# A change to a kernel

A Trainium2 kernel in raw Bass. Each change is traced through the code before it is run; then its result is given, and at the end why.

## The inputs

From the reference program:

~~~python
D_MODEL = 1024
BATCH = 1
SEQ = 256
DEPTH = 2
DEC_BATCH = 1
DEC_SEQ = 512
PAST_LEN = 128
GRID_W = 64
N_MIXERS = 2
EXPAND = 2
BRANCH_WIDTH = EXPAND * D_MODEL
SSD_HEAD_DIM = 64
SSD_HEADS = BRANCH_WIDTH // SSD_HEAD_DIM
SSD_GROUPS = 4
SSD_STATE = 128
SSD_CONV = 5
SSD_CHUNK = 128
SSD_CONV_DIM = BRANCH_WIDTH + 2 * SSD_GROUPS * SSD_STATE
NA_HEAD_DIM = 64
NA_HEADS = BRANCH_WIDTH // NA_HEAD_DIM
NA_KH = 8
NA_KW = 16
MEM_TOKENS = 256
MEM_HEADS = 4
MEM_HEAD_DIM = D_MODEL // MEM_HEADS
MEM_WIDTH = MEM_HEADS * MEM_HEAD_DIM
MIX_WIDTH = BRANCH_WIDTH + MEM_WIDTH
SSD_IN = MIX_WIDTH + SSD_CONV_DIM + 2 * SSD_HEADS + MEM_WIDTH
NA_IN = MIX_WIDTH + 3 * BRANCH_WIDTH + MEM_WIDTH
N_SSD_LAYERS = (DEPTH + 1) // 2
N_NA_LAYERS = DEPTH // 2
EPS = 1e-6
kernel_name = 'hybrid_ssd_natten_memory_encoder'
_drawn_inputs = setup_inputs
def setup_inputs(seed: int = 0) -> dict:
    key = jax.random.key(seed)
    ks = jax.random.split(key, 20)
    f32 = jnp.float32
    def nrm(k, shape, scale):
        return jax.random.normal(k, shape, f32) * scale
    def dt_bias(k):
        dt = jnp.exp(jax.random.uniform(k, (N_SSD_LAYERS, SSD_HEADS), f32,
                                        np.log(1e-3), np.log(1e-1)))
        return dt + jnp.log(-jnp.expm1(-dt))
    def a_log(k):
        return jnp.log(jax.random.uniform(k, (N_SSD_LAYERS, SSD_HEADS), f32, 1.0, 16.0))
    return {
        'x_prompt': nrm(ks[0], (BATCH, SEQ, D_MODEL), 1.0),
        'x_sample': nrm(ks[1], (DEC_BATCH, DEC_SEQ, D_MODEL), 1.0),
        'mem_prompt': nrm(ks[2], (BATCH, MEM_TOKENS, D_MODEL), 1.0),
        'mem_sample': nrm(ks[3], (DEC_BATCH, MEM_TOKENS, D_MODEL), 1.0),
        'pre_g': 1.0 + nrm(ks[4], (DEPTH, D_MODEL), 0.02),
        'post_g': 1.0 + nrm(ks[5], (DEPTH, D_MODEL), 0.02),
        'mem_g': 1.0 + nrm(ks[6], (DEPTH, D_MODEL), 0.02),
        'w_mem_kv': nrm(ks[7], (DEPTH, D_MODEL, 2 * MEM_WIDTH), D_MODEL ** -0.5),
        'w_out': nrm(ks[8], (DEPTH, MIX_WIDTH, D_MODEL), MIX_WIDTH ** -0.5),
        'ssd_w_in': nrm(ks[9], (N_SSD_LAYERS, D_MODEL, SSD_IN), D_MODEL ** -0.5),
        'ssd_conv_w': nrm(ks[10], (N_SSD_LAYERS, SSD_CONV, SSD_CONV_DIM), SSD_CONV ** -0.5),
        'ssd_conv_b': nrm(ks[11], (N_SSD_LAYERS, SSD_CONV_DIM), 0.02),
        'ssd_dt_bias_f': dt_bias(ks[12]),
        'ssd_dt_bias_b': dt_bias(ks[13]),
        'ssd_a_log_f': a_log(ks[14]),
        'ssd_a_log_b': a_log(ks[15]),
        'ssd_d': 1.0 + nrm(ks[16], (N_SSD_LAYERS, SSD_HEADS), 0.02),
        'ssd_norm_g': 1.0 + nrm(ks[17], (N_SSD_LAYERS, BRANCH_WIDTH), 0.02),
        'na_w_in': nrm(ks[18], (N_NA_LAYERS, D_MODEL, NA_IN), D_MODEL ** -0.5),
        'na_rpb': nrm(ks[19], (N_NA_LAYERS, NA_HEADS, 2 * NA_KH - 1, 2 * NA_KW - 1), 0.1),
    }
def setup_inputs(seed=0):
    import zlib
    import numpy as np
    out = dict(_drawn_inputs(seed))
    spreads = {}
    factors = {'mem_g': 8.0, 'ssd_d': 14.027, 'ssd_norm_g': 8.413, 'na_rpb': 22.668}
    for name, (base, spread) in spreads.items():
        noise = np.random.default_rng([zlib.crc32(name.encode()), seed]).standard_normal(out[name].shape)
        drawn = base * np.exp(spread * noise) if base else spread * noise
        out[name] = jnp.asarray(drawn.astype(out[name].dtype))
    for name, factor in factors.items():
        out[name] = (out[name] * factor).astype(out[name].dtype)
    return out
~~~

## The kernel

This version passes the check below. Parts that the changes do not touch are left out, as marked.

~~~python
from contextlib import ExitStack
import concourse.bass as bass
from concourse import mybir
P = 128
D = 1024
KC = D // P
NP_, NS = 256, 512
T = NP_ + NS
NT = T // P
MIX = 3072
INNER = 2048
CONV = 3072
HEADS = 32
PAIRS = HEADS // 2
# ... lines 15 to 18 left out
AXX = mybir.AxisListType.X
NEG = -1e30
SPAN = [(0, NP_), (NP_, T)]
S_XBC, S_DT, S_Q = MIX, MIX + CONV, MIX + CONV + 2 * HEADS
N_Q, N_K, N_V, N_QM = MIX, MIX + INNER, MIX + 2 * INNER, MIX + 3 * INNER
class Count:
# ... lines 25 to 27 left out
        self.at, self.per, self.base = self.k, per, i * per
# ... lines 29 to 34 left out
    def value(self):
        return self.base + self.k
class Chain:
    def __init__(self, eng, sem, start=0):
        self.eng, self.sem, self.n = eng, sem, Count(start)
    def add(self, ins):
        ins.then_inc(self.sem, 1)
        self.n.next()
        return self.n.value
    def wait(self, value=None):
        self.eng.wait_ge(self.sem, self.n.value if value is None else value)
    def link(self, ins):
        self.add(ins)
        self.wait()
def encoder_kernel(nc, x_prompt, x_sample, mem_prompt, mem_sample, pre_g, post_g, mem_g, w_mem_kv, w_out,
# ... lines 50 to 52 left out
    with ctx:
        ctx.enter_context(nc.allow_non_contiguous_dma(reason="small constants"))
        def sb(name, shape, dt=F32):
# ... lines 56 to 63 left out
        ident, mask_u, mask_l, ones = (sb(n, [P, P]) for n in ("ident", "mask_u", "mask_l", "ones"))
        eps = sb("eps", [P, 1])
        rssd = sb("rssd", [P, NT])
        NR = 25032
        R = sb("R", [P, NR])
        bank = [ctx.enter_context(nc.psum_tensor(f"bank{i}", [P, 512], F32)) for i in range(8)]
        DB, A = bank[0:2], bank[2:8]
# ... lines 71 to 95 left out
        half_done, dense_free = sem("half_done"), sem("dense_free")
        out_done, out_added = sem("out_done"), sem("out_added")
        mix_ready = sem("mix_ready")
        passed = sem("passed")
        dve_c, act_c, pool_c = sem("dve_c"), sem("act_c"), sem("pool_c")
        U = {k: Count() for k in ("sp", "pool", "pe", "act", "dve")}
        HF, HD = ({k: Count() for k in ("pe", "act", "dve")} for _ in range(2))
        OF, OD = ({k: Count() for k in ("pe", "dve", "sp")} for _ in range(2))
        MX = {k: Count() for k in ("pe", "dve")}
# ... lines 105 to 109 left out
        def load_unit(sp, src, dims):
            s = U["sp"].k % 2
            dst = Wraw[:, s, :].rearrange("p (k c) -> p k c", k=dims)
# ... lines 113 to 122 left out
        def split_unit(pool):
            u, c = U["pool"], CH["pool"]
            s = u.k % 2
            pool.wait_ge(raw_landed[s], u.base * 8 + 16 * (u.k // 2 + 1))
            pool.wait_ge(unit_done, u.value + 1)
            settle(pool)
            pool.tensor_scalar(Wh[:, s, :], Wraw[:, s, :], 1.0, 1.0, ALU.mult, ALU.mult).then_inc(pool_c, 1)
            c.next()
            pool.wait_ge(pool_c, c.value)
            pool.tensor_tensor(Wl[:, s, :], Wraw[:, s, :], Wh[:, s, :].bitcast(F32), ALU.subtract)\
                .then_inc(w_ready, 1)
            u.next()
        def settle(eng):
            eng.sem_inc(passed, 1)
        def pe_dense(pe, spans=SPAN, units=1):
            u, h, hd = U["pe"], HF["pe"], HD["pe"]
            s = u.k % 2
            pe.wait_ge(w_ready, u.value + 3)
            wh = Wh[:, s, :].rearrange("p (k c) -> p k c", k=KC)
            wl = Wl[:, s, :].rearrange("p (k c) -> p k c", k=KC)
            for t0, t1 in spans:
                pe.wait_ge(dense_free, h.value + 1)
                for k in range(KC):
                    for i, (w, x) in enumerate(((wh, Hh), (wh, Hl), (wl, Hh))):
                        mm = pe.matmul(DB[h.k % 2][:, 0:t1 - t0], w[:, k, :], x[:, k, t0:t1],
                                       start=(k == 0 and i == 0), stop=(k == KC - 1 and i == 2))
                h.next()
                if t1 == spans[-1][1]:
                    mm.then_inc(unit_done, units)
                else:
                    mm.then_inc(half_done, 1)
# ... lines 154 to 162 stand in the diff
                else:
                    for _ in range(units):
                        u.next()
                    act.wait_ge(unit_done, u.value + 2)
                fn(DB[h.k % 2]).then_inc(dense_free, 1)
                h.next()
        def take_spans(act, dst, func=ACT.Copy, scale=1.0):
            act_take(act, [lambda b: act.activation(dst[:, 0:NP_], b[:, 0:NP_], func, scale=scale),
                           lambda b: act.activation(dst[:, NP_:T], b[:, 0:NS], func, scale=scale)])
        def pe_out(pe):
            u, o, od, m = U["pe"], OF["pe"], OD["pe"], MX["pe"]
            m.next()
            pe.wait_ge(mix_ready, m.value)
            for half in range(2):
                s = u.k % 2
                pe.wait_ge(w_ready, u.value + 3)
                wh = Wh[:, s, :].rearrange("p (k c) -> p k c", k=2)
                wl = Wl[:, s, :].rearrange("p (k c) -> p k c", k=2)
                for i in range(NT):
                    pe.wait_ge(out_added, o.value + 1)
                    for k in range(2):
                        for j, (x, w) in enumerate(((Mh, wh), (Ml, wh), (Mh, wl))):
                            mm = pe.matmul(A[4 + o.k % 2][:, :], x[:, k, i * P:(i + 1) * P], w[:, k, :],
                                           start=(k == 0 and j == 0), stop=(k == 1 and j == 2))
                    o.next()
                    if i < NT - 1:
                        mm.then_inc(out_done, 1)
                        od.next()
# ... lines 191 to 199 stand in the diff
                    if i < NT - 1:
                        od.next()
                        dve.wait_ge(out_done, od.value)
                    else:
# ... lines 204 to 209 stand in the diff
                    s.l = eng.Fori(0, trips)
                    i = s.l.__enter__()
                    for c, per in counts:
# ... lines 213 to 309 left out
        class ByColumn:
            def rows(self, i):
                return 4 if i < 2 else 8
            def __call__(self, H, k, i):
                t0, t1 = SPAN[0] if i < 2 else SPAN[1]
                r, i = (4, i) if i < 2 else (8, i - 2)
                return H[:, k, t0:t1].rearrange("p k (c r) -> p k r c", r=r)[:, :, 2 * i:2 * i + 2, :]
        def memory_phase(L):
# ... lines 318 to 356 left out
            with nc.Block() as block:
# ... lines 358 to 390 left out
                def _(act):
# ... lines 392 to 402 left out
                    with loop(act, 4, [(U["act"], 6), (HF["act"], 8), (HD["act"], 4)]) as i:
# ... lines 404 to 407 left out
                        for t in range(NT):
                            if t % 2 == 0:
                                act.wait_ge(max_ready, i * 3 + (t // 2 + 1))
                            act.activation(prob[:, t, :], A[t // 2][:, (t % 2) * 256:(t % 2 + 1) * 256], ACT.Exp,
                                           bias=nmax[:, t:t + 1], accum_out=psum_[:, t:t + 1])\
# ... lines 413 to 525 left out
        def ssd_phase():
            w_in = ssd_w_in[0]
            r = Region()
# ... lines 529 to 574 stand in the diff
                return 4 + sum((m < LAST) + group_unit(m) + 1 for m in range(n))
            def unit_index(n):
                return dense_index(n) + sum(2 * out_in(m) for m in range(n))
            def conv_index(n):
                return 3 + n + sum(group_unit(m) for m in range(n))
            def x_silu(n):
                return conv_index(n - 1) + 1 if n else 3
# ... lines 582 to 588 stand in the diff
            def evicted_z(n):
                return evicted(dense_index(n) + (n < LAST) + group_unit(n))
            def out_unit(n):
                return unit0 + unit_index(n) + (n < LAST) + group_unit(n) + 1
            with nc.Block() as block:
                @block.sync
                def _(sp):
# ... lines 596 to 603 left out
                    for h in range(2):
                        sp.dma_start(dcol[H64[h], :], ssd_d[0].rearrange("(n h) -> h n", h=2)[h:h + 1, :]
                                     .broadcast_to([64, PAIRS])).then_inc(cst[2], 16)
# ... lines 607 to 612 left out
                    load_f(sp, w_in, slice(S_DT, S_DT + P))
                    load_b(0)
                    load_c(0)
# ... lines 616 to 622 stand in the diff
                    sp.wait_ge(dt_steps, 8)
                    sp.dma_start(acs_dram, acsf[0:64, :]).then_inc(acs_stored, 16)
# ... lines 625 to 643 stand in the diff
                            sp.wait_ge(padded, 32)
                            for rr in range(15):
                                src = bass.AP(rp_dram.tensor, (14 - rr) * 80 + 31, [[1200, HEADS], [-1, 16], [1, 32]])
                                sp.dma_start(gs_dram[:, :, rr, :], src).then_inc(expanded, 16)
                        if n == 2:
                            for rr in range(7):
                                src = bass.AP(rp_dram.tensor, (10 - rr) * 80 + 31, [[1200, HEADS], [-1, 32], [1, 48]])
                                sp.dma_start(gp_dram[:, :, rr, :], src).then_inc(expanded, 16)
                    load_out(sp, 0, slice(14 * P, 16 * P))
                    sp.wait_ge(expanded, 22 * 16)
# ... lines 654 to 679 stand in the diff
                    act.activation(cw, A[0][:, 0:160], ACT.Copy).then_inc(dt_steps, 1)
                    act.wait_ge(cst[1], 64)
                    act_take(act, [lambda b: act.activation(dx[0:64, 0:NP_], b[0:64, 0:NP_], ACT.Identity,
                                                            bias=dtb[0:64, 0:1]),
                                   lambda b: act.activation(dx[0:64, NP_:T], b[0:64, 0:NS], ACT.Identity,
                                                            bias=dtb[0:64, 0:1])])
                    act.wait_ge(dense_free, evicted(0))
                    act.activation(dw[0:64, :], dx[0:64, :], ACT.Abs).then_inc(dt_steps, 1)
                    act.wait_ge(dt_steps, 2)
                    act.activation(du[0:64, :], dw[0:64, :], ACT.Exp, scale=-1.0).then_inc(dt_steps, 1)
# ... lines 690 to 696 stand in the diff
                        def part(at, to, w):
                            def take(b):
                                act.activation(raw[:, s, at:at + w], b[:, 0:w], ACT.Copy)
# ... lines 700 to 706 stand in the diff
                            o = t0 and 2
                            i = act.activation(dst[:, t0:t1], conv[:, j % 2, t0 + o:t1 + o], ACT.Silu,
                                               bias=cw[:, m + 120:m + 121])
                        i.then_inc(silu_done, 1)
                    act.wait_ge(zeroed, 1)
                    take_raw(0, 16)
# ... lines 713 to 726 stand in the diff
                        g, a = n // 4, n % 2
                        if n % 4 == 0:
                            act.wait_ge(bc_done, g + 1)
                            if n:
                                act.wait_ge(states_done, n)
# ... lines 732 to 781 stand in the diff
                            U["act"].next()
# ... lines 783 to 798 stand in the diff
                    c.add(dve.scalar_tensor_tensor(du[x64, :], dw[x64, :], -1.0, du[x64, :], ALU.add, ALU.subtract))
                    c.link(dve.reciprocal(acsf[x64, :], dw[x64, :]))
                    c.link(dve.tensor_tensor(du[x64, :], du[x64, :], acsf[x64, :], ALU.mult))
                    dve.wait_ge(dt_steps, 5)
                    c.link(dve.tensor_tensor(dl[x64, :], dl[x64, :], du[x64, :], ALU.subtract))
                    dve.scalar_tensor_tensor(dtf[x64, :], dx[x64, :], 0.0, dl[x64, :], ALU.max, ALU.add)\
                        .then_inc(dt_dve, 1)
# ... lines 806 to 841 stand in the diff
                        dve.wait_ge(hi_ready, n + 1)
                        i = dve.scalar_tensor_tensor(Ml[:, n % 2, :], y, cw[:, n + 144:n + 145],
                                                     Mh[:, n % 2, :].bitcast(F32), ALU.mult, ALU.subtract)
                        if n % 2:
                            i.then_inc(mix_ready, 1)
                        else:
                            c.link(i)
                    for n in range(PAIRS):
                        g, a = n // 4, n % 2
                        if n % 4 == 0:
                            dve.wait_ge(bc_done, g + 1)
                            for q, (c0, c1) in enumerate(((0, 2), (2, 6))):
                                b = A[q][:, 0:(c1 - c0) * P].rearrange("p (c l) -> p c l", l=P)
                                for m, dst in ((mask_u, cb_u), (mask_l, cb_l)):
                                    i = dve.tensor_tensor(dst[:, c0:c1, :], b, m[:, :].unsqueeze(1)
# ... lines 857 to 889 stand in the diff
                            for d, (dst, src, ch) in enumerate((fwd, bwd)):
                                for h in range(2):
# ... lines 892 to 895 left out
                                    if d == 1 and h == 1:
                                        if dst == 1:
                                            i.then_inc(carried, 1)
                                        else:
# ... lines 900 to 935 stand in the diff
                    dve.wait_ge(gated, PAIRS)
                    low_part(LAST)
# ... lines 938 to 943 stand in the diff
                def _(pe):
                    pe.wait_ge(cst[0], 48)
                    pe.transpose(A[0][:, 0:120], stage[0:120, 0, :], ident[0:120, 0:120])
                    pe.transpose(A[0][:, 120:160], stage[0:40, 1, :], ident[0:40, 0:40]).then_inc(cw_turned, 1)
# ... lines 948 to 950 left out
                    pe.wait_ge(dt_dve, 3)
                    pe.wait_ge(dt_steps, 1)
# ... lines 953 to 972 left out
                    def chunk(bank2, ch):
                        return bank2[ch > 1][:, (ch if ch < 2 else ch - 2) * P:][:, 0:P]
                    def group_bc(g):
                        pe.wait_ge(silu_done, b_silu(g))
                        pe.wait_ge(out_added, OF["pe"].value + 2)
                        if g:
                            pe.wait_ge(bt_taken, g)
                        for ch in range(NT):
                            pe.transpose(chunk((A[5], A[4]), ch), bT[:, ch * P:(ch + 1) * P], ident[:, :])
                        pe.wait_ge(silu_done, c_silu(g))
# ... lines 983 to 991 stand in the diff
                        pe.wait_ge(silu_done, x_silu(n))
                        if n:
                            pe.wait_ge(carried, n)
                        for ch in range(NT):
                            mm = pe.transpose(chunk(A[2:4], ch), xs[:, a, ch * P:(ch + 1) * P], ident[:, :])
# ... lines 997 to 1013 stand in the diff
                        pe.wait_ge(dec_ready, n + 1)
# ... lines 1015 to 1039 stand in the diff
            qF, kF, vF, z, y = (r(T) for _ in range(5))
            V_FROM = [NP_ + t for t in (0, 64, 128, 192, 320, 384)] + [0, 96, 128]
            vT = r(len(V_FROM), P)
# ... lines 1043 to 1045 left out
            S_AT = [0, 256, 512, 704, 896, 1056]
# ... lines 1047 to 1088 left out
                    steps(sp, [(U["sp"], 10)], step, lambda: load_out(sp, 1, slice(14 * P, 16 * P)))
# ... lines 1090 to 1379 left out
    for i, shape in enumerate(_OUTS):
# ... lines 1381 to 1384 left out
~~~

## The check

Each version is built for the chip and then run in the instruction-level simulator with its race detector on. The run must end, and the outputs must be finite and agree with the reference within bounds. A version can fail by a data race, a semaphore race, a deadlock, NaN or inf, wrong values, a read of memory that it has not written, or a refusal by the build. The simulator fills memory that was never written with NaN and refuses most reads of bytes that still belong to an earlier tile. The race detector takes semaphore waits and drains, with what follows from them, as order. Queue order serves between TensorE's matmuls and transposes, except in the row-tile case below; on another engine it does not order a compute instruction's write after an earlier compute instruction's read, whatever the distance. It also counts as data races, when nothing orders them, two engines on one PSUM bank and 32-partition quadrant, reads included; two matmuls from different row tiles of one tiling mode into one bank and quadrant; and two Pool instructions in which different Q7 cores both read or both write the same 16 partitions, the cores being counted from each operand's start partition. A wait on an engine's compute instruction covers its earlier compute instructions. Most reads of SBUF or PSUM bytes last written under another tensor's name are refused, padding included.

## Change 1, to the kernel above

~~~diff
--- before.py
+++ after.py
@@ -154,9 +154,11 @@
                     hd.next()
             for _ in range(units):
                 u.next()
-        def act_take(act, fns, units=1):
+        def act_take(act, fns, units=1, between=None):
             u, h, hd = U["act"], HF["act"], HD["act"]
             for n, fn in enumerate(fns):
+                if n and between is not None:
+                    between()
                 if n < len(fns) - 1:
                     act.wait_ge(half_done, hd.value + 1)
                     hd.next()
@@ -191,9 +193,9 @@
                     else:
                         mm.then_inc(unit_done, 1)
                 u.next()
-        def dve_out(dve):
+        def dve_out(dve, halves=(0, 1), then=None):
             u, o, od = U["dve"], OF["dve"], OD["dve"]
-            for half in range(2):
+            for half in halves:
                 u.next()
                 for i in range(NT):
                     dst = acc[:, i, half * 512:(half + 1) * 512]
@@ -204,6 +206,8 @@
                         dve.wait_ge(unit_done, u.value + 2)
                     dve.tensor_tensor(dst, A[4 + o.k % 2][:, :], dst, ALU.add).then_inc(out_added, 1)
                     o.next()
+                    if then is not None and i % 3 == 1:
+                        then(i // 3)
         def loop(eng, trips, counts):
             class L:
                 def __enter__(s):
@@ -529,46 +533,48 @@
             raw = r(2, T + 6)
             conv = r(2, T + 2)
             xs = r(2, T)
-            xtok = r(2, NT, P)
-            xw = r(2, NT, P)
-            bT, cT = r(T), r(T)
+            xx = r(4, NT, P)
+            xw, xdt = xx[:, 0:2, :, :], xx[:, 2:4, :, :]
+            bT, cT = r(T), r(2, T)
             btok = r(NT, P)
             cb_u, cb_l = r(NT, P), r(NT, P)
             ab = r(2, 2, T)
-            seg, low, dec = r(NT, 2, P), r(NT, 2, P), r(NT, 2, P)
-            z, y, sq = r(T), r(T), r(T)
+            cs = r(2, 2, 4, P)
+            seg, dec = r(NT, 2, P), r(NT, 2, P)
+            z, y = r(T), r(T)
             prev = r(2, 4, P)
-            dt_tok, acs_tok, w_tok, tot_tok = (r(NT, 64) for _ in range(4))
-            sqsum = r(T)
+            acs_tok, tot_tok = r(NT, 64), r(NT, 64)
+            wt = r(4, PAIRS, NT * 2)
+            ssum = r(NT)
             cw = r(160)
             dcol = r(PAIRS)
             dtb, alog, ea = r(1), r(1), r(1)
             sd = btok[:, 0, 0:NT]
             def flat(t):
-                return t.rearrange("p c h l -> p (c h l)")
+                return t.rearrange("p a b c -> p (a b c)")
+            flat_cs = cs.rearrange("p d h s l -> p (d h s l)")
             dtf, dx = flat(seg)[:, 0:T], flat(seg)[:, T:2 * T]
-            du, dw = flat(low)[:, 0:T], flat(low)[:, T:2 * T]
+            du, dw = flat(xw)[:, 0:T], flat(xw)[:, T:2 * T]
             dl, acsf = z, y
             af = flat(dec)[:, 0:T]
             a_tok = flat(dec)[:, T:T + 384].rearrange("p (c h) -> p c h", h=64)
             stage = cb_u[:, 0:2, :]
             cst = [sem(f"g_const{i}") for i in range(3)]
-            (cw_turned, dt_steps, dt_dve, dt_pe, acs_stored, ab_landed, conv_done, silu_done,
-             bc_done, cb_taken, bt_taken, x_turned, x_taken, xw_ready, states_done, prev_set, carried,
-             dd_ready, seg_ready, seg_exp, ab_exp, dec_ready, cs_ready, y_done, gated, hi_ready,
-             sq_done, sq_summed, summed, rooted, zeroed, padded, expanded) = (
+            (cw_turned, dt_steps, dt_dve, dt_pe, acs_stored, ab_landed, conv_done, silu_done, bc_done, cb_taken,
+             bt_taken, x_turned, x_scaled, states_done, prev_set, carried, seg_ready, seg_exp, ab_exp, dec_ready,
+             cs_ready, y_done, gated, hi_ready, sq_done, sq_summed, summed, reduced, rooted, zeroed, padded,
+             expanded) = (
                 sem("g_" + x) for x in (
                     "cw_turned", "dt_steps", "dt_dve", "dt_pe", "acs_stored", "ab_landed", "conv_done", "silu_done",
-                    "bc_done", "cb_taken", "bt_taken", "x_turned", "x_taken", "xw_ready",
-                    "states_done", "prev_set", "carried", "dd_ready", "seg_ready",
-                    "seg_exp", "ab_exp", "dec_ready", "cs_ready", "y_done", "gated", "hi_ready", "sq_done",
-                    "sq_summed", "summed", "rooted", "zeroed", "padded", "expanded"))
+                    "bc_done", "cb_taken", "bt_taken", "x_turned", "x_scaled", "states_done", "prev_set", "carried",
+                    "seg_ready", "seg_exp", "ab_exp", "dec_ready", "cs_ready", "y_done", "gated", "hi_ready",
+                    "sq_done", "sq_summed", "summed", "reduced", "rooted", "zeroed", "padded", "expanded"))
             F_DST, B_DST = (1, 3, 4, 5), (0, 2, 3, 4)
             F_SRC, B_SRC = (0, 2, 3, 4), (1, 3, 4, 5)
             H64 = [slice(0, 64), slice(64, 128)]
             LAST = PAIRS - 1
             def group_unit(n):
-                return n % 2 == 1 and n < 12
+                return 2 * (n % 4 == 1 and n < 12)
             def out_in(n):
                 return n % 2 == 0 and n >= 2
             def dense_index(n):
@@ -582,7 +588,7 @@
             def b_silu(g):
                 return conv_index(4 * g - 3) + 2 if g else 1
             def c_silu(g):
-                return conv_index(4 * g - 1) + 2 if g else 2
+                return conv_index(4 * g - 3) + 3 if g else 2
             unit0, half0, mix0 = U["pe"].k, HF["pe"].k, MX["pe"].k
             def evicted(dense):
                 return half0 + 2 * (dense + 1) + 2
@@ -616,7 +622,7 @@
                     load_x(0)
                     sp.wait_ge(zeroed, 1)
                     sp.dma_start(rp_dram.rearrange("h r c -> (h r c)").rearrange("(p x) -> p x", p=P),
-                                 sqsum[:, 0:300]).then_inc(padded, 16)
+                                 flat_cs[:, 0:300]).then_inc(padded, 16)
                     load_x(1)
                     sp.wait_ge(padded, 16)
                     sp.dma_start(rp_dram[:, :, 24:55], na_rpb[0]).then_inc(padded, 16)
@@ -625,19 +631,21 @@
                     sp.wait_ge(acs_stored, 16)
                     def load_ab(n):
                         if n:
-                            sp.wait_ge(y_done, n)
+                            sp.wait_ge(ab_exp, n)
+                            sp.wait_ge(seg_ready, n)
                         sp.dma_start(ab.rearrange("p d h t -> p d (h t)"),
                                      acs_dram.rearrange("(d h) t -> d (h t)", d=2)[:, n * 2 * T:(n + 1) * 2 * T]
                                      .unsqueeze(0).broadcast_to([P, 2, 2 * T])).then_inc(ab_landed, 16)
+                    load_ab(0)
                     for n in range(PAIRS):
                         if 0 < n < LAST:
                             load_x(n + 1)
-                        load_ab(n)
-                        if n % 4 == 1 and n < 12:
+                        if group_unit(n):
                             load_b(n // 4 + 1)
-                        if n % 4 == 3 and n < 12:
                             load_c(n // 4 + 1)
                         load_f(sp, w_in, slice(n * P, (n + 1) * P))
+                        if n < LAST:
+                            load_ab(n + 1)
                         if out_in(n):
                             load_out(sp, 0, slice((n - 2) * P, n * P))
                         if n == 1:
@@ -654,26 +662,8 @@
                 @block.gpsimd
                 def _(pool):
                     chain(pool, "pool")
-                    def add_squares(n):
-                        pool.wait_ge(sq_done, n + 1)
-                        pool.tensor_tensor(sqsum, sqsum, sq, ALU.add).then_inc(sq_summed, 1)
-                        pool.wait_ge(sq_summed, n + 1)
-                    for _ in range(5):
+                    for _ in range(unit_index(PAIRS) + 2):
                         split_unit(pool)
-                    pool.wait_ge(padded, 16)
-                    for n in range(PAIRS):
-                        split_unit(pool)
-                        if group_unit(n) or out_in(n):
-                            split_unit(pool)
-                        if n:
-                            add_squares(n - 1)
-                        if out_in(n):
-                            split_unit(pool)
-                        if n + 2 < PAIRS:
-                            split_unit(pool)
-                    split_unit(pool)
-                    split_unit(pool)
-                    add_squares(LAST)
                 @block.scalar
                 def _(act):
                     act.wait_ge(cw_turned, 1)
@@ -690,7 +680,7 @@
                     act.activation(ea[0:64, :], alog[0:64, :], ACT.Exp).then_inc(dt_steps, 1)
                     act.wait_ge(dt_dve, 1)
                     act.activation(dl[0:64, :], dw[0:64, :], ACT.Ln).then_inc(dt_steps, 1)
-                    def take_raw(j, m):
+                    def take_raw(j, m, between=None):
                         s = j % 2
                         if j >= 2:
                             act.wait_ge(silu_done, j - 1)
@@ -700,7 +690,7 @@
                                 return act.activation(conv[:, s, to:to + w], b[:, 0:w], ACT.Copy,
                                                       scale=cw[:, m + 48:m + 49])
                             return take
-                        act_take(act, [part(2, 0, NP_), part(NP_ + 4, NP_ + 2, NS)])
+                        act_take(act, [part(2, 0, NP_), part(NP_ + 4, NP_ + 2, NS)], between=between)
                     def silu(j, m, dst):
                         act.wait_ge(conv_done, j + 1)
                         for t0, t1 in SPAN:
@@ -713,14 +703,14 @@
                     take_raw(1, 20)
                     silu(0, 16, bT)
                     take_raw(2, 0)
-                    silu(1, 20, cT)
+                    silu(1, 20, cT[:, 0, :])
                     act.wait_ge(dt_pe, 3)
                     act.activation(acs_tok, A[2][:, 0:384].rearrange("p (c h) -> p c h", h=64), ACT.Copy)\
                         .then_inc(dt_steps, 1)
                     act.activation(acsf[0:64, 0:512], A[4][0:64, :], ACT.Copy).then_inc(dt_steps, 1)
                     act.activation(acsf[0:64, 512:T], A[5][0:64, 0:256], ACT.Copy).then_inc(dt_steps, 1)
                     act.wait_ge(dt_dve, 5)
-                    act.activation(w_tok, w_tok, ACT.Exp).then_inc(dt_steps, 1)
+                    act.activation(wt[:, 0:2, :, :], wt[:, 0:2, :, :], ACT.Exp).then_inc(dt_steps, 1)
                     act.activation(tot_tok, tot_tok, ACT.Exp).then_inc(dt_steps, 1)
                     silu(2, 0, xs[:, 0, :])
                     for n in range(PAIRS):
@@ -732,50 +722,47 @@
                             act.activation(btok[:, 0:2, :], A[5][:, 0:NP_].rearrange("p (c l) -> p c l", l=P), ACT.Copy)
                             act.activation(btok[:, 2:6, :], A[4][:, :].rearrange("p (c l) -> p c l", l=P), ACT.Copy)\
                                 .then_inc(bt_taken, 1)
-                        act.wait_ge(x_turned, n + 1)
-                        if n >= 2:
-                            act.wait_ge(y_done, n - 1)
-                        act.activation(xtok[:, a, 0:2, :], A[2][:, 0:NP_].rearrange("p (c f) -> p c f", f=P), ACT.Copy)
-                        act.activation(xtok[:, a, 2:6, :], A[3][:, :].rearrange("p (c f) -> p c f", f=P), ACT.Copy)\
-                            .then_inc(x_taken, 1)
+                        act.wait_ge(ab_landed, 16 * (n + 1))
+                        if n:
+                            act.wait_ge(y_done, n)
+                        else:
+                            act.wait_ge(padded, 16)
+                        for d, dst in enumerate((F_DST, B_DST)):
+                            for s0, s1 in ((0, 1), (1, 4)):
+                                i = act.activation(cs[:, d, :, s0:s1, :].rearrange("p h s l -> p h (s l)"),
+                                                   ab[:, d, :, dst[s0] * P:(dst[s1 - 1] + 1) * P], ACT.Exp)
+                        i.then_inc(ab_exp, 1)
+                        def decay():
+                            act.wait_ge(seg_ready, n + 1)
+                            for ch in range(NT):
+                                for h in range(2):
+                                    at = 32 + 2 * n + h
+                                    i = act.activation(seg[:, ch, h, :], seg[:, ch, h, :], ACT.Exp,
+                                                       bias=acs_tok[:, ch, at:at + 1])
+                            i.then_inc(seg_exp, 1)
                         j = conv_index(n)
                         if n < LAST:
-                            take_raw(j, n + 1)
+                            take_raw(j, n + 1, decay)
+                        else:
+                            decay()
                         act.wait_ge(states_done, n + 1)
-                        if n:
-                            act.wait_ge(y_done, n)
                         act.activation(prev[:, 0, 0:2, :], A[2][:, 0:256].rearrange("p (s f) -> p s f", f=P), ACT.Copy)
                         act.activation(prev[:, 1, 0, :], A[3][:, 0:P], ACT.Copy)
                         act.activation(prev[:, 1, 3, :], A[3][:, 3 * P:4 * P], ACT.Copy).then_inc(prev_set, 1)
-                        act.wait_ge(seg_ready, n + 1)
-                        act.activation(seg, seg, ACT.Exp).then_inc(seg_exp, 1)
-                        for d, dst in enumerate((F_DST, B_DST)):
-                            for s0, s1 in ((0, 1), (1, 4)):
-                                v = ab[:, d, :, dst[s0] * P:(dst[s1 - 1] + 1) * P]
-                                i = act.activation(v, v, ACT.Exp)
-                        i.then_inc(ab_exp, 1)
                         if group_unit(n):
-                            take_raw(j + 1, g + (17 if n % 4 == 1 else 21))
-                        else:
-                            if n:
-                                act.wait_ge(gated, n)
-                            take_spans(act, z, ACT.Silu)
-                        if n < LAST:
-                            if n >= 1:
-                                act.wait_ge(gated, n)
+                            take_raw(j + 1, g + 17)
                             silu(j, n + 1, xs[:, 1 - a, :])
-                        if group_unit(n):
-                            act.wait_ge(gated, n)
-                            take_spans(act, z, ACT.Silu)
-                            if n % 4 == 1:
-                                silu(j + 1, g + 17, bT)
-                            else:
-                                act.wait_ge(cs_ready, n + 1)
-                                silu(j + 1, g + 21, cT)
-                        act.wait_ge(gated, n + 1)
+                            take_raw(j + 2, g + 21)
+                            silu(j + 1, g + 17, bT)
                         if n:
                             act.wait_ge(sq_summed, n)
-                        act.activation(sq, y, ACT.Square).then_inc(sq_done, 1)
+                        take_spans(act, z, ACT.Silu)
+                        if group_unit(n):
+                            silu(j + 2, g + 21, cT[:, 1 - g % 2, :])
+                        elif n < LAST:
+                            silu(j, n + 1, xs[:, 1 - a, :])
+                        act.wait_ge(gated, n + 1)
+                        act.activation(z, y, ACT.Square).then_inc(sq_done, 1)
                         if out_in(n):
                             act.wait_ge(unit_done, out_unit(n) + 2 + 2)
                             U["act"].next()
@@ -783,16 +770,20 @@
                         act.activation(Mh[:, a, :], y, ACT.Copy, scale=cw[:, n + 144:n + 145]).then_inc(hi_ready, 1)
                     U["act"].next()
                     U["act"].next()
-                    act.wait_ge(summed, 1)
-                    act.activation(sd, A[0][:, 0:NT], ACT.Sqrt, scale=1.0 / INNER, bias=eps[:, 0:1]).then_inc(rooted, 1)
+                    act.wait_ge(reduced, 1)
+                    act.activation(sd, ssum, ACT.Sqrt, scale=1.0 / INNER, bias=eps[:, 0:1]).then_inc(rooted, 1)
                 @block.vector
                 def _(dve):
                     c = chain(dve, "dve")
                     dve.memset(raw, 0.0)
                     dve.memset(conv, 0.0)
-                    dve.memset(sqsum, 0.0).then_inc(zeroed, 1)
+                    dve.memset(flat_cs[:, 0:300], 0.0).then_inc(zeroed, 1)
                     x64 = slice(0, 64)
                     shape = [P, NT, 2, P]
+                    def by_pair(t):
+                        return t.rearrange("p n (c h) -> p c n h", h=2)
+                    def direction(t, d):
+                        return t.rearrange("p (c d n h) -> p c d n h", c=NT, d=2, h=2)[:, :, d, :, :]
                     dve.wait_ge(dt_steps, 4)
                     dve.tensor_scalar(dw[x64, :], du[x64, :], 1.0, None, ALU.add).then_inc(dt_dve, 1)
                     dve.wait_ge(dt_dve, 1)
@@ -806,36 +797,48 @@
                     dve.wait_ge(dt_dve, 2)
                     dve.tensor_scalar(af[x64, :], dtf[x64, :], ea[x64, 0:1], -1.0, ALU.mult, ALU.mult)\
                         .then_inc(dt_dve, 1)
+                    def tap(j, m, i):
+                        k = (0, 1, 3, 4)[i]
+                        x, o, w = raw[:, j % 2, :], conv[:, j % 2, :], T + 2
+                        i = dve.scalar_tensor_tensor(o, x[:, k:k + w], cw[:, m + 24 * k:m + 24 * k + 1], o,
+                                                     ALU.mult, ALU.add)
+                        if k < 4:
+                            c.link(i)
+                        else:
+                            i.then_inc(conv_done, 1)
                     def conv5(j, m, dense):
                         dve.wait_ge(dense_free, evicted(dense))
-                        x, o, w = raw[:, j % 2, :], conv[:, j % 2, :], T + 2
-                        for k in (0, 1, 3, 4):
-                            i = dve.scalar_tensor_tensor(o, x[:, k:k + w], cw[:, m + 24 * k:m + 24 * k + 1], o,
-                                                         ALU.mult, ALU.add)
-                            if k < 4:
-                                c.link(i)
-                            else:
-                                i.then_inc(conv_done, 1)
+                        for i in range(4):
+                            tap(j, m, i)
                     conv5(0, 16, 1)
                     dve.wait_ge(dt_pe, 1)
-                    c.add(dve.tensor_copy(dt_tok, A[0][:, 0:384].rearrange("p (c h) -> p c h", h=64)))
+                    for d in range(2):
+                        c.add(dve.tensor_copy(by_pair(wt[:, 2 + d, :, :]), direction(A[0][:, 0:384], d)))
                     dve.wait_ge(dt_steps, 1)
                     dve.tensor_copy(a_tok, A[1][:, 0:384].rearrange("p (c h) -> p c h", h=64)).then_inc(dt_dve, 1)
                     conv5(1, 20, 2)
                     dve.wait_ge(dt_pe, 3)
                     dve.wait_ge(dt_steps, 6)
                     c.add(dve.tensor_copy(tot_tok, A[3][:, 0:384].rearrange("p (c h) -> p c h", h=64)))
-                    dve.tensor_tensor(w_tok, A[3][:, 0:384].rearrange("p (c h) -> p c h", h=64), acs_tok,
-                                      ALU.subtract).then_inc(dt_dve, 1)
+                    flat_acs = acs_tok.rearrange("p c h -> p (c h)")
+                    for d in range(2):
+                        i = dve.tensor_tensor(by_pair(wt[:, d, :, :]), direction(A[3][:, 0:384], d),
+                                              direction(flat_acs, d), ALU.subtract)
+                        if d:
+                            i.then_inc(dt_dve, 1)
+                        else:
+                            c.add(i)
                     conv5(2, 0, 3)
                     dve.wait_ge(dt_steps, 10)
-                    dve.tensor_tensor(w_tok, w_tok, dt_tok, ALU.mult).then_inc(dt_dve, 1)
+                    c.add(dve.tensor_tensor(wt[:, 0:2, :, :], wt[:, 0:2, :, :], wt[:, 2:4, :, :], ALU.mult))
+                    c.link(dve.tensor_tensor(acs_tok[:, :, 0:32], acs_tok[:, :, 0:32], acs_tok[:, :, 32:64],
+                                             ALU.subtract))
+                    dve.tensor_scalar(acs_tok[:, :, 32:64], acs_tok[:, :, 32:64], -1.0, None, ALU.mult)\
+                        .then_inc(dt_dve, 1)
                     dve.wait_ge(cst[2], 32)
                     dve.wait_ge(dt_dve, 6)
                     c.link(dve.memset(acc[:, :, :], 0.0))
                     U["dve"].k, HF["dve"].k = unit0 + 4, half0 + 8
-                    def per_token(t, n, d):
-                        return t[:, :, n * 2 + 32 * d:n * 2 + 32 * d + 2].unsqueeze(3).broadcast_to(shape)
                     def both_heads(t):
                         return t.unsqueeze(2).broadcast_to(shape)
                     def low_part(n):
@@ -857,33 +860,39 @@
                                                           .broadcast_to([P, c1 - c0, P]), ALU.mult)
                             i.then_inc(cb_taken, 1)
                             dve.wait_ge(cb_taken, g + 1)
-                        dve.wait_ge(x_taken, n + 1)
-                        if n:
-                            dve.wait_ge(states_done, n)
-                        for d in range(2):
+                        dve.wait_ge(x_turned, n + 1)
+                        for q, (c0, c1) in enumerate(((0, 2), (2, 6))):
+                            ch = slice(2 * c0, 2 * c1)
+                            pieces = [P, 4, 2 * (c1 - c0), 64]
                             i = dve.tensor_tensor(
-                                xw[:, d, :, :].rearrange("p c (h f) -> p c h f", h=2),
-                                xtok[:, a, :, :].rearrange("p c (h f) -> p c h f", h=2),
-                                w_tok[:, :, n * 2 + 32 * d:n * 2 + 32 * d + 2].unsqueeze(3).broadcast_to([P, NT, 2, 64]),
-                                ALU.mult)
-                            if d:
-                                i.then_inc(xw_ready, 1)
+                                xx.rearrange("p k c (h f) -> p k (c h) f", h=2)[:, :, ch, :],
+                                A[2 + q][:, 0:(c1 - c0) * P].rearrange("p (c f) -> p c f", f=64).unsqueeze(1)
+                                .broadcast_to(pieces),
+                                wt[:, :, n, ch].unsqueeze(3).broadcast_to(pieces), ALU.mult)
+                            if q:
+                                i.then_inc(x_scaled, 1)
                             else:
                                 c.add(i)
-                        if n:
-                            dve.wait_ge(y_done, n)
-                        c.link(dve.tensor_tensor(dec, both_heads(cb_u), per_token(dt_tok, n, 0), ALU.mult))
-                        c.link(dve.tensor_tensor(low, both_heads(cb_l), per_token(dt_tok, n, 1), ALU.mult))
-                        dve.tensor_tensor(dec, dec, low, ALU.add).then_inc(dd_ready, 1)
+                        dve.wait_ge(ab_landed, 16 * (n + 1))
+                        c.link(dve.tensor_tensor(
+                            seg, ab[:, 0, :, :].rearrange("p h (c l) -> p c h l", l=P),
+                            acs_tok[:, :, n * 2:n * 2 + 2].unsqueeze(3).broadcast_to(shape), ALU.subtract))
+                        dve.tensor_tensor(seg, seg, ab[:, 1, :, :].rearrange("p h (c l) -> p c h l", l=P), ALU.min)\
+                            .then_inc(seg_ready, 1)
                         if n and n % 2 == 0:
                             low_part(n - 1)
-                        dve.wait_ge(ab_landed, 16 * (n + 1))
-                        c.link(dve.tensor_tensor(seg, ab[:, 0, :, :].rearrange("p h (c l) -> p c h l", l=P),
-                                                 per_token(acs_tok, n, 0), ALU.subtract))
-                        dve.wait_ge(dd_ready, n + 1)
-                        c.link(dve.tensor_tensor(low, ab[:, 1, :, :].rearrange("p h (c l) -> p c h l", l=P),
-                                                 per_token(acs_tok, n, 1), ALU.subtract))
-                        dve.tensor_tensor(seg, seg, low, ALU.min).then_inc(seg_ready, 1)
+                        dve.wait_ge(ab_exp, n + 1)
+                        dve.wait_ge(silu_done, c_silu(g))
+                        for d, dst in enumerate((F_DST, B_DST)):
+                            for s0, s1 in ((0, 1), (1, 4)):
+                                t0, t1 = dst[s0] * P, (dst[s1 - 1] + 1) * P
+                                v = cs[:, d, :, s0:s1, :].rearrange("p h s l -> p h (s l)")
+                                i = dve.tensor_tensor(v, v, cT[:, g % 2, t0:t1].unsqueeze(1)
+                                                      .broadcast_to([P, 2, t1 - t0]), ALU.mult)
+                        i.then_inc(cs_ready, 1)
+                        dve.wait_ge(seg_exp, n + 1)
+                        c.add(dve.tensor_tensor(dec, seg, both_heads(cb_u), ALU.mult))
+                        dve.tensor_tensor(seg, seg, both_heads(cb_l), ALU.mult).then_inc(dec_ready, 1)
                         dve.wait_ge(prev_set, n + 1)
                         f, b = A[2], A[3]
                         for fwd, bwd in (((2, 1, 3), (2, 3, 4)), ((3, 2, 4), (1, 2, 3))):
@@ -900,36 +909,26 @@
                                             c.link(i)
                                     else:
                                         c.add(i)
-                        dve.wait_ge(seg_exp, n + 1)
-                        dve.wait_ge(dd_ready, n + 1)
-                        dve.tensor_tensor(dec, dec, seg, ALU.mult).then_inc(dec_ready, 1)
-                        dve.wait_ge(ab_exp, n + 1)
-                        dve.wait_ge(silu_done, c_silu(g))
-                        for d, dst in enumerate((F_DST, B_DST)):
-                            for s0, s1 in ((0, 1), (1, 4)):
-                                t0, t1 = dst[s0] * P, (dst[s1 - 1] + 1) * P
-                                v = ab[:, d, :, t0:t1]
-                                i = dve.tensor_tensor(v, v, cT[:, t0:t1].unsqueeze(1).broadcast_to([P, 2, t1 - t0]),
-                                                      ALU.mult)
-                        i.then_inc(cs_ready, 1)
                         j, dense = conv_index(n), dense_index(n)
-                        if n < LAST:
+                        if out_in(n):
+                            U["dve"].k = out_unit(n)
+                            dve.wait_ge(dense_free, evicted(dense))
+                            for half in range(2):
+                                dve_out(dve, (half,), lambda k: tap(j, n + 1, 2 * half + k) if n < LAST else None)
+                        elif n < LAST:
                             conv5(j, n + 1, dense)
                         if group_unit(n):
-                            conv5(j + 1, g + (17 if n % 4 == 1 else 21), dense + 1)
+                            conv5(j + 1, g + 17, dense + 1)
+                            conv5(j + 2, g + 21, dense + 2)
                         dve.wait_ge(y_done, n + 1)
                         if n:
                             dve.wait_ge(hi_ready, n)
-                            dve.wait_ge(sq_done, n)
                             dve.wait_ge(mix_ready, mix0 + n // 2)
                         for q, (t0, t1) in enumerate(SPAN):
                             c.link(dve.scalar_tensor_tensor(y[:, t0:t1], xs[:, a, t0:t1], dcol[:, n:n + 1],
                                                             A[q][:, 0:t1 - t0], ALU.mult, ALU.add))
                         dve.wait_ge(dense_free, evicted_z(n))
                         dve.tensor_tensor(y, y, z, ALU.mult).then_inc(gated, 1)
-                        if out_in(n):
-                            U["dve"].k = out_unit(n)
-                            dve_out(dve)
                         if n % 2 == 0:
                             dve.wait_ge(gated, n + 1)
                             low_part(n)
@@ -938,6 +937,9 @@
                     U["dve"].k = unit0 + unit_index(PAIRS)
                     dve_out(dve)
                     HF["dve"].k = half0 + 2 * dense_index(PAIRS)
+                    dve.wait_ge(summed, 1)
+                    dve.tensor_reduce(ssum, A[0][:, 256:256 + PAIRS * NT].rearrange("p (n i) -> p i n", i=NT), AXX, ALU.add)\
+                        .then_inc(reduced, 1)
                     dve.wait_ge(rooted, 1)
                     c.link(dve.reciprocal(rssd[:, :], sd))
                 @block.tensor
@@ -983,9 +985,15 @@
                         if g:
                             pe.wait_ge(gated, 4 * g)
                         for ch in range(NT):
-                            mm = pe.matmul(chunk(A[0:2], ch), bT[:, ch * P:(ch + 1) * P], cT[:, ch * P:(ch + 1) * P],
+                            mm = pe.matmul(chunk(A[0:2], ch), bT[:, ch * P:(ch + 1) * P], cT[:, g % 2, ch * P:(ch + 1) * P],
                                            start=True, stop=True)
                         mm.then_inc(bc_done, 1)
+                    def squares(n, signal=sq_summed):
+                        pe.wait_ge(sq_done, n + 1)
+                        for i in range(NT):
+                            mm = pe.matmul(A[0][:, 256 + n * NT + i:257 + n * NT + i], z[:, i * P:(i + 1) * P],
+                                           ones[:, 0:1], start=True, stop=True)
+                        mm.then_inc(signal, 1)
                     group_bc(0)
                     for n in range(PAIRS):
                         g, a = n // 4, n % 2
@@ -997,17 +1005,20 @@
                         mm.then_inc(x_turned, 1)
                         if n < LAST:
                             pe_dense(pe)
-                        pe.wait_ge(xw_ready, n + 1)
+                        pe.wait_ge(x_scaled, n + 1)
                         pe.wait_ge(bt_taken, g + 1)
                         for d, src in enumerate((F_SRC, B_SRC)):
                             for s in range(4):
                                 mm = pe.matmul(A[2 + d][:, s * P:(s + 1) * P], btok[:, src[s], :],
                                                xw[:, d, src[s], :], start=True, stop=True)
                         mm.then_inc(states_done, 1)
-                        if group_unit(n):
+                        pe.wait_ge(cb_taken, g + 1)
+                        if n:
+                            squares(n - 1)
+                        for _ in range(group_unit(n) + 1):
                             pe_dense(pe)
-                        pe_dense(pe)
-                        pe.wait_ge(cb_taken, g + 1)
+                        if out_in(n):
+                            pe_out(pe)
                         if n:
                             pe.wait_ge(gated, n)
                         pe.wait_ge(carried, n + 1)
@@ -1015,25 +1026,20 @@
                         pe.wait_ge(cs_ready, n + 1)
                         for ch in range(NT):
                             carries = [(d, dst.index(ch)) for d, dst in enumerate((F_DST, B_DST)) if ch in dst]
-                            for h in range(2):
-                                pe.matmul(chunk(A[0:2], ch)[H64[h], :], xtok[:, a, ch, H64[h]], dec[:, ch, h, :],
-                                          start=True, stop=False)
+                            for d, weight in enumerate((dec, seg)):
+                                for h in range(2):
+                                    pe.matmul(chunk(A[0:2], ch)[H64[h], :], xdt[:, d, ch, H64[h]], weight[:, ch, h, :],
+                                              start=(d == 0), stop=False)
                             for d, s in carries:
                                 for h in range(2):
                                     mm = pe.matmul(chunk(A[0:2], ch)[H64[h], :], prev[:, d, s, H64[h]],
-                                                   ab[:, d, h, ch * P:(ch + 1) * P], start=False,
+                                                   cs[:, d, h, s, :], start=False,
                                                    stop=((d, s) == carries[-1]))
                         mm.then_inc(y_done, 1)
                         if n % 4 == 3 and n < 12:
                             group_bc(g + 1)
-                        if out_in(n):
-                            pe_out(pe)
                     pe_out(pe)
-                    pe.wait_ge(mix_ready, MX["pe"].value)
-                    pe.wait_ge(sq_summed, PAIRS)
-                    for i in range(NT):
-                        mm = pe.matmul(A[0][:, i:i + 1], sqsum[:, i * P:(i + 1) * P], ones[:, 0:1], start=True, stop=True)
-                    mm.then_inc(summed, 1)
+                    squares(LAST, summed)
         def attention_phase():
             w_in = na_w_in[0]
             r = Region()
~~~

### Trace

1. Hunks in order.
   - `act_take` gains `between`. `dve_out` gains `halves` and `then`.
   - The region gets `xx`, a two-slot `cT`, `cs`, `wt` and `ssum`. It loses `xtok`, `low`, `sq`, `sqsum`, `dt_tok` and `w_tok`. The semaphore list changes.
   - `group_unit` becomes 2 at n=1,5,9, and `c_silu` changes with it.
   - SP pads `rp_dram` from `flat_cs` and prefetches `load_ab`.
   - Pool only splits.
   - ACT writes `cs`, exponentiates `seg` in `decay`, and squares into `z`.
   - DVE scales x out of A[2]/A[3], forms `seg`, `cs` and `dec`, and spreads the taps over `dve_out`.
   - PE sums squares into A[0] columns 256 onward, moves `pe_out` earlier, and uses `xdt`, `dec`, `seg` and `cs`.

2. Space, in fp32 words.
   - 1548+1540+1536 = 4624; `xx` 3072 gives 7696; `bT` and `cT` 2304 give 10000; `btok` 768 and `cb` 1536 give 12304.
   - `ab` 3072 and `cs` 2048 give 17424; `seg` and `dec` 3072 give 20496; `z` and `y` 1536 give 22032; `prev` 1024 gives 23056.
   - The two `tok` tensors 768 and `wt` 768 give 24592; 6+160+16+3 gives 24777.
   - `NR` is 25032, so it fits.

3. Indices. At n=1, `j = conv_index(1)` = 4. The silus are 4 (x), 5 (b) and 6 (c), so `b_silu(1)` = 6 and `c_silu(1)` = 7, which match increments after silu 5 and silu 6. PE order x, b, c, z equals the SP order `load_x`, `load_b`, `load_c`, `load_f`. `cT[:, 1 - g % 2]` at n=5 overwrites slot 0, last read in pair 3, and ACT has passed `gated` 4 and more. These counts agree.

4. Does SP's wait on `ab_exp` n+1 inside trip n starve PE? ACT reaches `ab_exp` n+1 after `y_done` n, which needs only units loaded through trip n-1. `seg_ready` n+1 needs `x_turned` and the `ab` load issued one trip before. Then `load_out` follows for `pe_out`. At n=2, PE's z dense needs ACT to empty DB. ACT takes z before waiting on `conv_done`, and DVE's taps stand in `dve_out`, fed by `pe_out`. No cycle appears.

5. Squares. `squares(n-1)` waits `sq_done` n and `cb_taken`. The y reads of A[0] for n-1 precede `gated`, hence `sq_done`. Its columns run to 256+96=352, while chunks 0 and 1 use 0 to 256. `start=True` clears has_written bits in the bank but keeps data, as the Trainium skill's PSUM page states. The y groups start afterwards, and each finishes before the next chunk's start. ACT overwrites `z` only after `sq_summed` n. The last call increments `summed`, and DVE waits for it. This closes.

6. The removed `dve.wait_ge(sq_done, n)` before writing `y`: ACT's `hi_ready` n instruction follows Square n-1, and DVE waits `hi_ready` n. A wait on a compute instruction covers its engine's earlier compute instructions. The removed `gated` wait before silu into `xs[:, 1-a]` is covered by ACT's `gated` n wait at the end of trip n-1 and by `y_done` n.

7. Setup of `wt`. `direction` splits 384 as 6×2×16×2, and `by_pair` gives [P,6,16,2] on the other side, so shapes agree. `acs_tok` is overwritten in place. Its earlier DVE reads lead to `dt_dve` 5, then ACT's Exp, then `dt_steps` 10, which DVE waits for. The subtraction is linked before `acs_tok[:, :, 32:64]` is negated. Algebra: min(F-(f-b), B)-b equals min(F-f, B-b), as before.

8. x scaling. For q=0, `ch` is 0:4 and pieces are [P,4,4,64]; for q=1, `ch` is 4:12 and pieces are [P,4,8,64]. One input is PSUM and the other SBUF, so the operands are legal. `du`/`dw` under `xw` had their last readers finished by `dt_steps` 10. PE writes A[2]/A[3] again only after `x_scaled`.

9. `cs` at n=0: ACT waits `padded` 16, so the DMA source read is finished. For n>0 it waits `y_done` n. DVE's in-place product waits `ab_exp`, and PE waits `cs_ready`. Closed.

10. The decay products on DVE are:
   `c.add(dve.tensor_tensor(dec, seg, both_heads(cb_u), ALU.mult))`
   `dve.tensor_tensor(seg, seg, both_heads(cb_l), ALU.mult).then_inc(dec_ready, 1)`
   The first reads all of `seg` (1536 words a partition). The second writes all of `seg`. Is there any wait between them? `Chain.add` is `ins.then_inc(self.sem, 1)` followed by a count step, and only `link` calls `self.wait()`. Nothing stands between the two lines. The wait before both, `seg_exp` n+1, orders ACT's exponential before them and says nothing about the first multiply's reads. `dec_ready` fires after the second.

11. Could queue order serve? The check says that on an engine other than TensorE it does not order a write after an earlier read, whatever the distance. The skill's VectorE page likewise says the DRAIN is not a data-visibility fence. Before the change, the same hazard on `low` was guarded: the add that read it raised `dd_ready`, and DVE waited `dd_ready` n+1 before writing `low` again. In this pair the reused tensor has no such wait. The second instruction's own read and write of `seg` are one in-place access and are harmless. The conflict lies between the first one's read and the second one's write, and it arises at n=0 and on every trip to n=15.

12. Remaining places. With `dve_out`, taps fall at i=1 and i=4 of each half, giving 0,1,2,3; the last raises `conv_done`. `dec` and `seg` are rewritten next trip only after `y_done`. The left-out PE lines for dt and acs cannot be checked.

13. Weighing. Deadlock, space and values show no fault in the printed lines. The unwaited write of `seg` after `dec`'s read of it is met in the first pair on every schedule, so the race detector should report a data race there first.

Verdict before the run: it fails with a data race (chance of passing: 5 in 100).

### Result

The version passed the check. It also gave the right result on a Trainium2 chip.

## Why change 1 passed

A near version failed with a data race:

~~~text
RaceCondition: Single-core race (core 0)
READ(R) without proper synchronization with prior op WRITE(R) that updates g_ab_landed to 32, but this READ only waited on g_ab_landed >= 16. The prior op is SDMA packets on HWDGE queue of SP (qSPDynamicHW) engines 0,1,2,3,4,5,6,7,8,9,10,11,12,13,14,15 (#66 on engine 0).
Prior Instruction I-1390 :  SP DMACopy wait:S[g_ab_exp]>=1 out=[dt.float32@R_set+12304:[[25032, 128], [1536, 2], [1, 1536]]] in=[dt.float32@acs_dram_set+1536:[[0, 128], [24576, 2], [1, 1536]]] queue=qSPDynamicHW mode=Copy oob_is_err=True cce_op=AluOpType.bypass single_packet=False ant_dge_precooked=True  update:S[g_ab_landed]+=16
[cut]
~~~

From that version to this one:

~~~diff
--- before.py
+++ after.py
@@ -633,4 +633,5 @@
                         if n:
                             sp.wait_ge(ab_exp, n)
+                            sp.wait_ge(seg_ready, n)
                         sp.dma_start(ab.rearrange("p d h t -> p d (h t)"),
                                      acs_dram.rearrange("(d h) t -> d (h t)", d=2)[:, n * 2 * T:(n + 1) * 2 * T]
@@ -731,5 +732,4 @@
                                 i = act.activation(cs[:, d, :, s0:s1, :].rearrange("p h s l -> p h (s l)"),
                                                    ab[:, d, :, dst[s0] * P:(dst[s1 - 1] + 1) * P], ACT.Exp)
-                        act.wait_ge(seg_ready, n + 1)
                         i.then_inc(ab_exp, 1)
                         def decay():
~~~

The easiest place to break was `ab`, which is now prefetched. It has one slot, and `load_ab(n + 1)` overwrites it during trip n, while ACT exponentiates from it into `cs` and DVE subtracts and takes the minimum from it. Two SP waits protect those reads: `sp.wait_ge(ab_exp, n)` for ACT and `sp.wait_ge(seg_ready, n)` for DVE. `seg_ready` is raised by the minimum, and the linked subtraction comes before it.

The near version lacked the second wait. Its `act.wait_ge(seg_ready, n + 1)` stood before `i.then_inc(ab_exp, 1)`, but `i` had already been issued, and the increment belongs to `i`. `ab_exp` therefore covered only ACT's reads. The message fits: the prior copy waited `g_ab_exp` >= 1, wrote at `R_set+12304` (the recounted start of `ab`) and took `g_ab_landed` to 32, while the reader had waited only for 16. The reader is likely DVE's `seg` instruction of pair 0.

The same wait also keeps the next copy from raising `ab_landed` before DVE's wait for 16 * (n + 1) is over. Before this change, `sp.wait_ge(y_done, n)` covered all of this.

`squares`, the region size and the tap counts hold as steps 2, 5 and 12 found.

The trace in hindsight. Steps 11 and 13 went wrong. Step 10 read the code rightly: the pair `c.add(dve.tensor_tensor(dec, seg, both_heads(cb_u), ALU.mult))` and the in-place `dve.tensor_tensor(seg, seg, both_heads(cb_l), ALU.mult)` indeed has no printed wait between its halves. The trace took it as a certain report. The run reported nothing, although the stated check reads as if it would. The code does not say why, and this stays unexplained.

Step 11 also stretched the VectorE page: its stale cases are reads after writes, whereas this is a write after a read. The page has the next op start only after the pipe empties unless it is not held. That text could have lowered the certainty about harm on a chip, though not settled the checker.

Step 4 asked only whether `load_ab` starves PE. No step asked whether its copy overwrites `ab` under DVE's reads, which `sp.wait_ge(seg_ready, n)` answers. The other recounts stand.

To carry over. When a load into a single-slot buffer is moved ahead, check that the issuing engine waits for every compute reader, directly or through another engine, and that each semaphore's increment sits on the last compute instruction that it is meant to cover or on a later compute instruction of the same engine, or follows a wait or an explicit drain that covers that instruction. A wait placed after an instruction adds nothing to that instruction's increment.
